# A change to a kernel

A Trainium2 kernel in raw Bass. Each change is traced through the code before it is run; then its result is given, and at the end why.

## The inputs

From the reference program:

~~~python
D_MODEL = 1024
BATCH = 1
SEQ = 256
DEPTH = 2
HEAD_DIM = 64
DIL_PAIRS = ((128, 1), (512, 4), (2048, 16))
N_DIL_GROUPS = len(DIL_PAIRS)
DIL_HEADS_PER_GROUP = 4
DIL_HEADS = N_DIL_GROUPS * DIL_HEADS_PER_GROUP
SB_HEADS = 4
DIL_WIDTH = DIL_HEADS * HEAD_DIM
SB_WIDTH = SB_HEADS * HEAD_DIM
DIL_OUT_WIDTH = DIL_HEADS_PER_GROUP * HEAD_DIM
N_BRANCHES = 2
IN_COLS = 3 * DIL_WIDTH + 3 * SB_WIDTH + N_BRANCHES * D_MODEL
D_FF = 2816
CONV_WIDTH = 3
ROPE_THETA = 500000.0
ROPE_DIM = HEAD_DIM // 4
Q_BLOCK = 128
NORM_EPS = 1e-5
MAX_POS_OFFSET = 4096
MASK_VALUE = -1e30
CHUNK = 64
N_MEM = 256
EPS = 1e-6
NEG_INF = -1e30
H_A = 8
DH_A = 64
D_LAT = 128
H_IDX = 8
DH_IDX = 64
TOPK_MAX = 256
H_B = 4
DH_B = 64
H_C = 16
H_C_KV = 2
G_C = H_C // H_C_KV
DH_C = 64
WINDOW = 128
WIN_CHUNKS = WINDOW // CHUNK
BAND = (WIN_CHUNKS + 1) * CHUNK
H_X = 4
DH_X = 64
D_FF_2 = 4 * D_MODEL
N_BUCKETS = 32
MAX_DIST = 1024
H_BIAS = H_A + H_B + H_C
N_EVEN = (DEPTH + 1) // 2
N_ODD = DEPTH // 2
def setup_inputs(seed=0):
    out = dict(first_inputs(seed))
    for name, value in second_inputs(seed + 1).items():
        if name != "x":
            out[name + "_2"] = value
    return out
def setup_inputs(seed=0):
    import zlib
    import numpy as np
    out = dict(_drawn_inputs(seed))
    spreads = {}
    factors = {'od_sinks_2': 8.0}
    for name, (base, spread) in spreads.items():
        noise = np.random.default_rng([zlib.crc32(name.encode()), seed]).standard_normal(out[name].shape)
        drawn = base * np.exp(spread * noise) if base else spread * noise
        out[name] = __import__('jax').numpy.asarray(drawn.astype(out[name].dtype))
    for name, factor in factors.items():
        out[name] = (out[name] * factor).astype(out[name].dtype)
    return out
~~~

## The kernel

This version passes the check below. Parts that the changes do not touch are left out, as marked.

~~~python
from contextlib import ExitStack
import concourse.bass as bass
import numpy as np
from concourse import mybir
F32 = mybir.dt.float32
F32R = mybir.dt.float32r
BF16 = mybir.dt.bfloat16
I32 = mybir.dt.int32
ALU = mybir.AluOpType
ACT = mybir.ActivationFunctionType
AX = mybir.AxisListType
P = 128
# ... lines 13 to 16 left out
DEPTH = 2
# ... lines 18 to 68 left out
RAW = 3
# ... lines 70 to 106 left out
class Plan:
    def __init__(self):
        self.chunks = []
        self.jobs = {}
        self.landed = []
        self.slot_total = [0] * RAW
# ... lines 113 to 115 left out
    def job(self, key, pieces):
        ids = []
        for kc, n, srcs in pieces:
            s = len(self.chunks) % RAW
# ... lines 120 to 123 left out
        self.jobs[key] = ids
# ... lines 125 to 129 left out
def build_network(nc, a, out):
    plan = Plan()
# ... lines 132 to 175 left out
    for l in range(DEPTH):
# ... lines 177 to 202 left out
        plan.job(("wo", l), tall(a["xa_wo_2"][l], 0, 2))
# ... lines 204 to 206 left out
        def w1(b):
            plan.job(("w1", l, b), [(KD, MB, [(0, MB, rows(a["mlp_w1_2"][l], 0, KD, MB * b, MB))])])
        w1(0)
        w1(1)
        for b in range(NMB):
            if b + 2 < NMB:
                w1(b + 2)
# ... lines 214 to 233 left out
    with ExitStack() as ctx:
# ... lines 235 to 239 left out
        raw = sb("raw", [P, RAW, CH])
# ... lines 241 to 302 left out
        landed = [sem(f"landed{i}") for i in range(RAW)]
# ... lines 304 to 327 left out
        hi_done = sem("hi_done")
        lo_done = sem("lo_done")
        lo_pool = sem("lo_pool")
# ... lines 331 to 477 left out
                hs.append((lambda qt, i=i, b=b: qT[b:b + 64, i // 2, qt * P:qt * P + P],
                           lambda nk, kv=kv, b=b: qT[b:b + 64, 8 + kv, 0:nk], causal, band_of(i),
                           lambda s, kv=kv: proj[:, s, 1152 + HD * kv:1152 + HD * kv + HD], i, out_columns(i), False))
            return hs
        def cross_heads():
            hs = []
            for i in range(HX):
                b = half(i)
                hs.append((lambda qt, i=i, b=b: qT[b:b + 64, i // 2, qt * P:qt * P + P],
                           lambda nk, i=i, b=b: qT[b:b + 64, 2 + i // 2, 0:nk], lambda qt: SEQ, lambda qt, nk: None,
                           lambda s, i=i: kvn[:, s, 256 + HD * i:256 + HD * i + HD], i, lambda qt, i=i: (6 + qt, HD * i), False))
            return hs
        stages = []
        for l in range(DEPTH):
            stages.append((("dil", l), dilated_units()))
        for l in range(DEPTH):
            if l % 2 == 0:
                heads = even_heads() + dsa_heads()
            else:
                heads = odd_heads()
            us = [head_unit(qt, *h) for j in range(0, len(heads), 2) for qt in range(TT) for h in heads[j:j + 2]]
            stages.append((("even" if l % 2 == 0 else "odd", l), us))
            stages.append((("cross", l), [head_unit(qt, *h) for qt in range(TT) for h in cross_heads()]))
        first_unit, n_units = {}, 0
        units_of = {}
        for k, us in stages:
            for d in us:
                d["wide"] = us[-1]["w"] > SEQ
                d["deep"] = k[0] == "cross"
                d["joint"] = k[0] == "even" and d["slot"] < 2 * HB
                d["columns"] = k[0] == "odd"
            first_unit[k], units_of[k] = n_units, us
            n_units += len(us)
        copied_by = []
        n_copies = {"dve": 0, "act": 0}
        for k, us in stages:
            for i, d in enumerate(us):
                if d["wide"]:
                    eng = ("dve", "act")[i % 2] if i < len(us) - 1 else "dve"
                elif k[0] == "even":
                    eng = "act" if d["joint"] or d["qt"] else "dve"
                else:
                    eng = (("dve", "dve", "dve", "act") if d["deep"] else ("act", "dve", "dve", "dve"))[i // 2 % 4]
# ... lines 521 to 527 stand in the diff
            else:
                eng.wait_ge(lo_done, m + 1 - sum(k < m for k in low_by_pool))
        def wait_copied(eng, u):
            by, n = copied_by[u]
            eng.wait_ge(at_yd if by == "dve" else at_ya, n)
        x_after, total = {}, 0
        for key in [k for l in range(DEPTH) for k in (("mix", l), ("ffn", l))] + [("final", 0)] + \
                [k for l in range(DEPTH) for k in (("y2", l), ("yx", l), ("ym", l))]:
            total += 2 * TT if key[0] in ("yx", "final") else 3 if key[0] in ("y2", "ym") else 2
            x_after[key] = total
        def x_count(what, l=0):
            return x_after[what, l]
        by_columns = [k for l in range(DEPTH) for k in (("pa", l), ("down", l, NFB - 1))]
        by_columns += [("w2", l, NMB - 1) for l in range(DEPTH)]
        def wait_product(eng, key, tt, c=1):
            if c == 0 and key in by_columns:
                eng.wait_ge(cols_out, TT * by_columns.index(key) + tt + 1)
            else:
                eng.wait_ge(pe_out, 4 * plan.jobs[key][-1] + 3 + tt)
        def wait_cross_out(eng, l, tt, c):
            if tt == c == 1:
                eng.wait_ge(pe_out, 4 * plan.jobs["wo", l][0] + 4)
            else:
                eng.wait_ge(wo_out, 3 * l + 2 * tt + c + 1)
        def gate_bank(c, tt):
            return ((7, 6), (5, 4), (7, 5), (7, 7))[c][tt]
        def gates_taken(l, c, tt):
            return TT * (NGC * l + c) + tt + 1
        def heads_split(i, last):
            return {4: 15, 5: 15, 6: 15, 7: last}.get(i, 10 + i)
        def wait_turned(eng, n, f=1):
            eng.wait_ge(pe_out, 4 * n + 3 + f)
        def halves_of(b0):
            return ps[:, b0:b0 + 2, 0:SEQ], ps[:, b0:b0 + 2, SEQ:512]
        def two(t):
            return t.rearrange("p (f n) -> p f n", f=2)
        def row_at(key, l):
            return 1 + (l if key == "xf" else DEPTH + l)
        def step_bank(b):
            return 6 if b % 2 == 0 else 4
        def evs_act(l, what):
            return 12 * l + 2 * (what + 1)
        def evs_act2(l, what, j=0):
# ... lines 571 to 644 left out
            if key[0] == "xx":
                return (4, 5, 0, 1)[key[2]]
            return 4 + plan.groups[key] % 2
        def odd_heads_at(g):
            return o_nat[:, g // 2, 512 * (g % 2):512 * (g % 2) + 512]
        def odd_spread(g):
            at = (1024, 2560)[g % 2]
            return work[:, at:at + 512]
        def index_banks(key):
            _, _, qt, g = key
            t = qt * (HA // 2) + g
            return bank_of(key), (6, 7, 6, 7, 6, 7, 7, 7)[t]
        def group_ready(eng, key):
            eng.wait_ge(pe_grp, plan.groups[key] + 1)
        @block.sync
        def _(sp):
            sp.dma_start(ident, a["cst"][:, C_ID:C_ID + P]).then_inc(ident_in, 16)
            x_src = a["x"][0].rearrange("(t p) d -> p t d", p=P)
            first = plan.chunks[0][2][0][2]
            kh, h = KD // 4, HALF
            sp.dma_start(raw[:, 0, 0:512], first[:, 0, :]).then_inc(first_block_in, 16)
            sp.dma_start(x[:, :, 256:512], x_src[:, :, 256:512]).then_inc(x_mid_in, 16)
            sp.dma_start(raw[:, 0, 512:h], first[:, 1, :]).then_inc(first_half_in, 16)
            sp.dma_start(raw[:, 0, h:CH].rearrange("p (k n) -> p k n", k=kh), first[:, kh:2 * kh, :]).then_inc(landed[0], 16)
            sp.dma_start(x[:, :, 512:D], x_src[:, :, 512:D]).then_inc(x_rest_in, 16)
            second = plan.chunks[1][2][0][2]
            sp.dma_start(raw[:, 1, 0:h].rearrange("p (k n) -> p k n", k=kh), second[:, 0:kh, :]).then_inc(second_half_in, 16)
            sp.dma_start(raw[:, 1, h:CH].rearrange("p (k n) -> p k n", k=kh), second[:, kh:2 * kh, :]).then_inc(landed[1], 16)
            for n in range(2, NCH):
                kc, cols, srcs = plan.chunks[n]
                if n == RAW:
                    sp.dma_start(cst[:, P:], a["cst"][:, P:C_ONE]).then_inc(cst_in, 16)
                    sp.dma_start(sum_rows, a["cst"][:, C_ONE:]).then_inc(rows_in, 16)
                    sp.dma_start(conv_rows[0:6, :], a["conv_w"].rearrange("l i d -> (l i) d")).then_inc(rows_in, 16)
                    sp.dma_start(conv_rows[6:8, :], a["conv_b"]).then_inc(rows_in, 16)
                    sp.dma_start(work[0:NBUCKET, 3840:3840 + NBIAS], a["rel_bias_table_2"]).then_inc(rows_in, 16)
                    sp.dma_start(gain_rows[0:2, :], a["norm_ffn"]).then_inc(rows_in, 16)
                    sp.dma_start(gain_rows[2:14, :], a["norm_g_2"].rearrange("l i d -> (l i) d")).then_inc(rows_in, 16)
                    sp.dma_start(gain_rows[14:16, :], a["xa_mem_norm_2"]).then_inc(rows_in, 16)
                    sp.dma_start(gain_rows[16:17, :], a["norm_final"].unsqueeze(0)).then_inc(rows_in, 16)
                    sp.dma_start(pos_i[:], a["positions"].rearrange("a (t p) -> p (a t)", p=P),
                                 allow_slow_non_contiguous=True).then_inc(pos_in, 16)
# ... lines 687 to 692 stand in the diff
            out_dst = out[0].rearrange("(t p) d -> p t d", p=P)
            n_ym = x_count("ym", DEPTH - 1)
            sp.wait_ge(x_ready, n_ym - 2)
            sp.dma_start(out_dst[:, 0, :], x[:, 0, :]).then_inc(stored, 16)
            for c in range(2):
                sp.wait_ge(x_ready, n_ym - 1 + c)
                sp.dma_start(out_dst[:, 1, 512 * c:512 * c + 512], x[:, 1, 512 * c:512 * c + 512]).then_inc(stored, 16)
            sp.wait_ge(stored, 48)
        @block.gpsimd
        def _(pool):
            nc.gpsimd.memset(small[:, 0, :], -0.5).then_inc(power_set, 1)
            pool.wait_ge(power_set, 1)
            n_ss, n_mean = [0], [0]
            def root(key, n_sums, mean=False, src=None, dst=None):
                i = NORM[key]
                n_ss[0] += n_sums
                if mean:
                    n_mean[0] += 1
                    pool.wait_ge(mean_ready, n_mean[0])
                else:
                    pool.wait_ge(ss_ready, n_ss[0])
                src = ss[:, i, 0:TT] if src is None else src
                dst = rstd[:, i, 0:TT] if dst is None else dst
                nc.gpsimd.tensor_tensor(dst, src, small[:, 0, 0:src.shape[-1]], ALU.pow).then_inc(rstd_ready, 1)
            def split_low(m):
                n, h = divmod(m, 2)
                kc, cols, _ = plan.chunks[n]
                w = kc // 2 * cols
                pool.wait_ge(hi_done, m + 1)
                if m >= HL:
                    pool.wait_ge(pe_out, 2 * (m - HL + 1))
                nc.gpsimd.tensor_tensor(wlo[:, m % HL, 0:w], raw[:, n % RAW, h * w:h * w + w],
                                        whi[:, m % HL, 0:w].bitcast(F32), ALU.subtract).then_inc(lo_pool, 1)
            line = BAND_SKEW * (PITCH + 1) + PITCH
            def band_store():
                pool.dma_start(bass.AP(band_dram.tensor, 0, [[line, NBIAS], [PITCH + 1, BAND_SKEW], [1, PITCH]]),
                               band_rows.unsqueeze(1).to_broadcast([NBIAS, BAND_SKEW, PITCH])).then_inc(band_out, 16)
            def band_load(h0, n, i):
                at = BAND_SKEW * i
                src = bass.AP(band_dram.tensor, h0 * line + P - 1 - at, [[PITCH, BAND_SKEW], [line, n], [1, SEQ]])
                pool.dma_start(band[at:at + BAND_SKEW, 0:n, :], src).then_inc(band_in, 16)
            def spread_shares(l):
                pool.wait_ge(share_ready, l + 1)
# ... lines 736 to 778 left out
            nc.gpsimd.tensor_tensor(rstd[:, NORM["x2", 0], 0:TT], rstd[:, NORM["x2 alone", 0], 0:TT], rstd[:, NORM["final",], 0:TT],
                                    ALU.mult).then_inc(rstd_ready, 1)
            pool.dma_start(uk_nat, a["ev_a_w_uk_2"][0].rearrange("(b h) d l -> (h d) b l", h=2)).then_inc(small_w_in, 16)
            pool.dma_start(uv.rearrange("p (h d) -> p h d", h=HA), a["ev_a_w_uv_2"][0].rearrange("h l d -> l h d")).then_inc(small_w_in, 16)
            for l in range(DEPTH):
                if l > 0:
                    pool.wait_ge(x_ready, x_count("ym", l - 1))
                    pool.dma_start(gain_b[:], a["norm_g_2"][l, 1].partition_broadcast(P)).then_inc(gainb_in, 16)
                    root(("x2", l), 2)
                if l % 2 == 0:
                    root(("ckv", l), 2)
                    parts = [[o_nat[:, qt, c0:c0 + 512].rearrange("p (h d) -> p h d", d=P) for c0 in (512, 0)] for qt in range(TT)]
                    for qt, (o, t) in enumerate(parts):
                        pool.wait_ge(diff_taken, TT * (l // 2) + qt + 1)
                        nc.gpsimd.tensor_tensor(t, o, o, ALU.mult).then_inc(diff_sq, 1)
                    for qt, (o, t) in enumerate(parts):
                        n = TT * (l // 2) + qt + 1
                        total, r = small[:, 2 + qt, 0:HB], small[:, 4 + qt, 0:HB]
                        pool.wait_ge(diff_sum, n)
                        nc.gpsimd.tensor_tensor(r, total, small[:, 0, 0:HB], ALU.pow).then_inc(diff_step, 1)
                        pool.wait_ge(diff_step, n)
                        nc.gpsimd.tensor_tensor(o, o, r.unsqueeze(2).to_broadcast([P, HB, P]), ALU.mult).then_inc(diff_ready, 1)
                else:
                    n_odd = HG * (l // 2)
                    def spread_weights(g):
                        pool.wait_ge(weights_ready, 2 * (l // 2) + g // 2 + 1)
                        if g >= 2:
                            pool.wait_ge(pe_grp, plan.groups["o2", l, g - 2] + 1)
                        nc.gpsimd.tensor_copy(odd_spread(g).rearrange("p (t h d) -> p t h d", t=TT, h=HG),
                                              rden[:, :, HG * g:HG * g + HG].unsqueeze(3).to_broadcast([P, TT, HG, HD])).then_inc(shares_spread, 1)
                    spread_weights(0)
                    spread_weights(1)
                    for g in range(2):
                        blk = slice(2 * g, 2 * g + 2)
                        pool.wait_ge(heads_hi, n_odd + g + 1)
                        nc.gpsimd.tensor_tensor(mlo[:, blk, :], two(odd_heads_at(g)), mhi[:, blk, :].bitcast(F32), ALU.subtract).then_inc(heads_lo, 1)
                    spread_weights(2)
                    spread_weights(3)
                for k, key in enumerate(("y2", "yx", "ym")):
                    if key == "ym" and l + 1 < DEPTH:
                        pool.dma_start(o_nat[:], a["mem_2"][0].rearrange("(t p) d -> p t d", p=P)).then_inc(mem_in, 16)
                        for i in range(BAND_LOADS):
                            pool.wait_ge(m_lo, NMB * l + i + 4)
# ... lines 822 to 827 stand in the diff
                    elif key == "ym" and l == DEPTH - 1:
                        i = NORM[key, l]
                        for tt in range(TT):
                            root((key, l), 2, True, ss[:, i, tt:tt + 1], rstd[:, i, tt:tt + 1])
                        break
                    else:
                        root((key, l), 4, True)
                    pool.wait_ge(x_ready, x_count(key, l))
                    if k < 2:
                        pool.dma_start(gain_b[:], a["norm_g_2"][l, 3 + 2 * k].partition_broadcast(P)).then_inc(gainb_in, 16)
                        if key == "yx":
                            for h in range(2):
                                split_low(2 * plan.jobs["w1", l, 1][0] + h)
                        root((("xx", "xm")[k], l), 2, k == 0)
        @block.tensor
        def _(pe):
            def half_chunk(n, h, hi, lo, k0, outs, first, final, stream=None, at=(0, 0), middle=None):
                kc, cols, _ = plan.chunks[n]
                kh, m = kc // 2, 2 * n + h
                if stream:
                    place = stream["place"]((k0 + (h + 1) * kh - 1) // 2)
                    stream["need"](place)
                wait_lo(pe, m)
                wh = whi[:, m % HL, 0:kh * cols].rearrange("p (k n) -> p k n", k=kh)
                wl = wlo[:, m % HL, 0:kh * cols].rearrange("p (k n) -> p k n", k=kh)
                for tt in range(TT):
                    rows_ = slice(tt * P, tt * P + P)
                    for k in range(kh):
                        kx = k0 + h * kh + k
                        for c0, w, bank in outs[tt]:
                            o = ps[:, bank, at[tt]:at[tt] + w]
                            nc.tensor.matmul(o, hi[:, kx, rows_], wh[:, k, c0:c0 + w], start=first and h == 0 and k == 0 and (tt == 0 or at[1] == 0),
                                             stop=False)
                        for c0, w, bank in outs[tt]:
                            o = ps[:, bank, at[tt]:at[tt] + w]
                            nc.tensor.matmul(o, hi[:, kx, rows_], wl[:, k, c0:c0 + w], start=False, stop=False)
                        for c0, w, bank in outs[tt]:
                            o = ps[:, bank, at[tt]:at[tt] + w]
                            mm = nc.tensor.matmul(o, lo[:, kx, rows_], wh[:, k, c0:c0 + w], start=False,
                                                  stop=final and h == 1 and k == kh - 1 and (tt == 1 or at[1] == 0))
                    mm.then_inc(pe_out, 1)
                    if middle and tt == 0:
# ... lines 870 to 1316 left out
            for l in range(DEPTH):
# ... lines 1318 to 1466 left out
                def query(tt, gs):
                    n = plan.jobs["wq", l][0]
                    for g in gs:
                        m = 2 * n + g // 2
                        if tt == 0:
                            if g % 2 == 0:
                                wait_lo(pe, m)
                            sxx["need"](g)
                        wh, wl = (w[:, m % HL, :].rearrange("p (k n) -> p k n", k=KD // 2) for w in (whi, wlo))
                        o = ps[:, 6 + tt, 0:SEQ]
                        rows_ = slice(tt * P, tt * P + P)
                        for k in (2 * g, 2 * g + 1):
                            nc.tensor.matmul(o, mhi[:, k, rows_], wh[:, k % 4, :], start=k == 0, stop=False)
                            m0 = nc.tensor.matmul(o, mhi[:, k, rows_], wl[:, k % 4, :], start=False, stop=False)
                            m1 = nc.tensor.matmul(o, mlo[:, k, rows_], wh[:, k % 4, :], start=False, stop=k == KD - 1)
                        if tt == 0:
                            sxx["turn_to"](g + 2)
                            if g == 3:
                                m1.then_inc(q_out, 1)
                        elif g % 2:
                            m0.then_inc(pe_out, 1)
                            m1.then_inc(pe_out, 1)
# ... lines 1489 to 1491 left out
                def cross_out(tt, c):
                    n = plan.jobs["wo", l][0]
# ... lines 1494 to 1511 left out
                def first_up():
# ... lines 1513 to 1515 left out
                    def weights(step, g):
                        m = 2 * plan.jobs["w1", l, step][0] + g // 2
# ... lines 1518 to 1528 left out
                                nc.tensor.matmul(both, wh[:, k % 4, f * P:f * P + P], act2[:, k, :, rows_], start=k == 0 and tt == 0, stop=False)
                    def low_weights(step, g):
                        m, (_, wl) = weights(step, g)
                        if g % 2 == 0:
                            wait_lo(pe, m)
                        for f in range(2):
                            top = ps[:, step_bank(step) + f, 0:SEQ]
                            for k in (2 * g, 2 * g + 1):
                                mm = nc.tensor.matmul(top, wl[:, k % 4, f * P:f * P + P], act2[:, k, 0], start=False, stop=k == KD - 1)
                            if g % 2:
                                mm.then_inc(pe_out, 1)
                    for g in range(3):
                        turn_to(0, g)
                    spare(2, 7)
                    high(0, 0, 0)
                    high(1, 0, 0, (0,))
                    turn_to(0, 3)
                    high(0, 0, 1)
                    high(1, 0, 0, (1,))
                    high(1, 0, 1)
                    high(0, 0, 2)
                    turn_to(1, 0)
                    high(1, 0, 2)
                    high(0, 0, 3)
                    turn_to(1, 1)
                    high(1, 0, 3)
                    for g in range(4):
                        high(0, 1, g)
                        if g < 2:
                            turn_to(1, g + 2)
                        low_weights(0, g)
                        high(1, 1, g)
                    for g in range(4):
                        low_weights(1, g)
                query(0, range(4))
                pe.wait_ge(ev_act, evs_act2(l, "k"))
                turn_blocks(("qkx", l, 0), [kvn[:, tt, b * P:(b + 1) * P] for b in range(2) for tt in range(TT)])
                query(1, (0, 1))
                turn_query(0)
                query(1, (2,))
                pe.wait_ge(grp_dve, plan.by_number[plan.groups["qkx", l, 0]][2])
                pe.wait_ge(grp_act, plan.by_number[plan.groups["qkx", l, 1]][1])
                scores, turn, values = attention_steps(("cross", l))
# ... lines 1572 to 1579 stand in the diff
                scores(4)
                scores(6)
                both_of(turn, 1)
                both_of(values, 0)
                both_of(turn, 2)
                both_of(values, 1)
                both_of(turn, 3)
                both_of(values, 2)
                turn_cross(0)
                both_of(values, 3)
                pe.wait_ge(grp_dve, plan.by_number[plan.groups["ox", l, 0]][2])
                cross_out(0, 0)
                turn_cross(1)
                cross_out(0, 1)
                pe.wait_ge(grp_dve, plan.by_number[plan.groups["ox", l, 1]][2])
                cross_out(1, 0)
                cross_out(1, 1)
                first_up()
                spread_row("xm", l)
                for b in range(NMB):
                    if b + 2 < NMB:
                        pe.wait_ge(m_sum, NMB * l + b + 1)
                        turned_chunk(plan.jobs["w1", l, b + 2][0], step_bank(b + 2))
                    pe.wait_ge(m_lo, NMB * l + b + 1)
                    if b == NMB - 2 and l + 1 < DEPTH:
                        pe.wait_ge(m_sum, NMB * (l + 1))
                        sm = memory_stream(l + 1)
                        sm["turn_to"](1)
                    if b == NMB - 1 and l + 1 < DEPTH:
                        sm["turn_to"](3)
                    tall_job(("w2", l, b), mhi, mlo, 2 * (b % 4), lambda tt, c: yb(tt, c), b == 0, b == NMB - 1)
        @block.scalar
        def _(act):
            n_split = [0]
            n_link = [0]
            def link(ins):
                n_link[0] += 1
                ins.then_inc(act_chain, 1)
                act.wait_ge(act_chain, n_link[0])
            def split_half(m_last):
                while n_split[0] <= min(m_last, 2 * NCH - 1):
                    m = n_split[0]
                    n, h = divmod(m, 2)
                    kc, cols, _ = plan.chunks[n]
                    w = kc // 2 * cols
                    if m == 0:
                        act.wait_ge(first_half_in, 16)
                        nc.scalar.copy(whi[:, 0, 512:w], raw[:, 0, 512:w]).then_inc(hi_done, 1)
                        n_split[0] += 1
                        continue
                    elif m == 2:
                        act.wait_ge(second_half_in, 16)
                    elif h == 0 or m in (1, 3):
                        act.wait_ge(landed[n % RAW], plan.landed[n])
                    if m >= HL:
                        act.wait_ge(pe_out, 2 * (m - HL + 1))
                    nc.scalar.copy(whi[:, m % HL, 0:w], raw[:, n % RAW, h * w:h * w + w]).then_inc(hi_done, 1)
                    n_split[0] += 1
# ... lines 1638 to 1831 left out
            for l in range(DEPTH):
# ... lines 1833 to 1922 left out
                        nc.scalar.copy(blocks(mhi, 2 * g), odd_heads_at(g)).then_inc(heads_hi, 1)
                    n0 = 2 * plan.jobs["out2", l, 0][0]
                    def odd_between(i):
                        last_product(i)
                        if i == 18:
                            sink_share(0)
                        if i in ODD_SPLITS:
                            split_half(n0 + 2 + ODD_SPLITS.index(i))
                        if i in ODD_TAKEN:
                            take_heads(ODD_TAKEN[i])
                        if i == 29:
                            heads_high(0)
                        if i == 32:
                            sink_share(1)
                        if i == 34:
                            heads_high(1)
                    split_half(n0 + 1)
                    attention(("odd", l), each=odd_between)
                    take_heads(3)
                    heads_high(2)
                    heads_high(3)
                    split_half(n0 + 4)
                g0, g1, g2, g3 = O2_GROUPS[l % 2]
                n0 = 2 * plan.jobs["out2", l, 0][0]
                if even:
                    split_half(n0)
                    stream_hi("o2", l, mhi, gs=(g1,), col=sub_col)
                    split_half(n0 + 2)
                    stream_hi("o2", l, mhi, gs=(g2,))
                    split_half(n0 + 4)
                    stream_hi("o2", l, mhi, gs=(g3,))
                split_half(n0 + 7)
                squares(lambda c: ("out2", l, c), "y2", l, y2b, (0,))
                split_half(n0 + 10)
                squares(lambda c: ("out2", l, c), "y2", l, y2b, (1,))
                split_half(n0 + 11)
                stream_hi("xx", l, mhi, row=gain_row["xx", l], gs=(0, 1, 2))
                stream_hi("xx", l, mhi, row=gain_row["xx", l], gs=(3,))
                act.wait_ge(x_ready, x_count("y2", l))
                nc.scalar.activation(junk_act[:, 0:2, :].rearrange("p i n -> p (i n)"), x[:, 1, :], ACT.Square, scale=D ** -0.5,
                                     accum_out=ss[:, NORM["xx", l], 1:2]).then_inc(ss_ready, 1)
                memory_product(l, "k", 2)
                split_half(n0 + 12)
# ... lines 1966 to 1976 stand in the diff
                    act.wait_ge(at_t, u + 1)
                    act.wait_ge(at_x, u - 3)
                    s = d["slot"]
                    nc.scalar.activation(step_of(1536, u, d), scores_of(u, d), ACT.Exp, scale=-1.0,
                                         bias=low[:, d["qt"], s:s + 1], accum_out=den[:, d["qt"], s:s + 1]).then_inc(at_e, 1)
                split_half(n0 + 14)
                act.wait_ge(at_x, u0 + 8)
                act.wait_ge(at_o, u0 + 2)
                nc.scalar.copy(values_of(u0 + 6, us[6], True), turned_pair(u0 + 6, us[6])).then_inc(at_ya, 1)
                def cross_hi(tt):
                    key = ("ox", l, tt)
                    group_ready(act, key)
                    nc.scalar.copy(mhi[:, 0:2, tt * P:tt * P + P], ps[:, bank_of(key), 0:SEQ].rearrange("p (b n) -> p b n", b=2)).then_inc(grp_act, 1)
                def cross_square(tt, c):
                    wait_cross_out(act, l, tt, c)
                    at = 2 * c + tt
                    nc.scalar.activation(junk_act[:, at, :], ps[:, yxb(tt, c), :], ACT.Square, scale=D ** -0.5,
                                         accum_out=ss[:, NORM["yx", l], at:at + 1]).then_inc(ss_ready, 1)
                def up_hi(tt, g):
                    key, row = ("xm", l, tt, g), gain_row["xm", l]
                    group_ready(act, key)
                    for b in range(2):
                        ins = nc.scalar.activation(ahi[:, 2 * g + b, tt * P:tt * P + P], ps[:, bank_of(key), b * P:b * P + P], ACT.Copy,
                                                   scale=gains[:, 2 * g + b, row:row + 1])
                    ins.then_inc(grp_act, 1)
                cross_hi(0)
                split_half(n0 + 15)
                cross_hi(1)
                cross_square(0, 0)
                cross_square(0, 1)
                cross_square(1, 0)
                split_half(n0 + 16)
                up_hi(0, 0)
                cross_square(1, 1)
                for g in (1, 2, 3):
                    up_hi(0, g)
                split_half(n0 + 17)
                for g in range(4):
                    up_hi(1, g)
                split_half(n0 + 18)
                for b in range(NMB):
                    g, m = NMB * l + b, 2 * plan.jobs["w1", l, b][0]
# ... lines 2019 to 2039 left out
        def _(dve):
# ... lines 2041 to 2051 left out
            def split_half(m_last):
                while n_split[0] <= min(m_last, 2 * NCH - 1):
                    m = n_split[0]
                    if m in low_by_pool:
                        n_split[0] += 1
                        continue
                    n, h = divmod(m, 2)
                    kc, cols, _ = plan.chunks[n]
                    w = kc // 2 * cols
                    dve.wait_ge(hi_done, m + 1)
                    if m == 0:
                        nc.vector.tensor_tensor(wlo[:, 0, 512:w], raw[:, 0, 512:w], whi[:, 0, 512:w].bitcast(F32), ALU.subtract).then_inc(lo_done, 1)
                        n_split[0] += 1
                        continue
                    nc.vector.tensor_tensor(wlo[:, m % HL, 0:w], raw[:, n % RAW, h * w:h * w + w],
                                            whi[:, m % HL, 0:w].bitcast(F32), ALU.subtract).then_inc(lo_done, 1)
                    n_split[0] += 1
# ... lines 2069 to 2517 left out
            for l in range(DEPTH):
# ... lines 2519 to 2695 left out
                            sink_args(0)
                        if i == 20:
                            weights(0)
                        if i == 30:
                            sink_args(1)
                        if i in ODD_SCALED:
                            scale_heads(ODD_SCALED[i])
                        if i == 35:
                            weights(1)
                        if i in ODD_LOWS:
                            split_half(n0 + 1 + ODD_LOWS.index(i))
                    n0 = 2 * plan.jobs["out2", l, 0][0]
                    split_half(n0)
                    attention(("odd", l), each=odd_between)
                g0, g1, g2, g3 = O2_GROUPS[l % 2]
                n0 = 2 * plan.jobs["out2", l, 0][0]
                if even:
                    stream_lo("o2", l, mhi, mlo, gs=(g1,), col=sub_col)
                    for qt in range(TT):
                        norm_out(("even", l), 4 * HB + 2 * qt, HA, heads_of(o_nat, qt, 0, HA), 4 * HB + 2 * HA)
                    split_half(n0 + 2)
                    stream_lo("o2", l, mhi, mlo, gs=(g2,))
                    split_half(n0 + 4)
                    stream_lo("o2", l, mhi, mlo, gs=(g3,))
                else:
                    for g in (2, 3):
                        scale_heads(g)
                    for g in (2, 3):
                        heads_low(g)
                    split_half(n0 + 4)
                split_half(n0 + 7)
                def before_second():
                    split_half(n0 + 10)
                add_normed("y2", l, [("out2", l, 0), ("out2", l, 1)], None, y2b, before_second)
                stream_lo("xx", l, mhi, mlo, row=gain_row["xx", l], gs=(0,))
                split_half(n0 + 11)
                stream_lo("xx", l, mhi, mlo, row=gain_row["xx", l], gs=(1, 2, 3))
                squares(("xx", l), lambda tt: x[:, tt, :], D, (0,))
                n_sq[0] += 1
                dve.wait_ge(ss_ready, n_sq[0])
                t = ss[:, NORM["xx", l], 1:2]
                nc.vector.tensor_scalar(t, t, EPS2, None, ALU.add).then_inc(mean_ready, 1)
# ... lines 2738 to 2744 stand in the diff
                    dve.wait_ge(at_s, u + 2)
                    nc.vector.tensor_reduce(low[:, d["qt"], d["slot"]:d["slot"] + 2], scores_pair(u), AX.X, ALU.min).then_inc(at_t, 2)
                def copied(p):
                    u, d = u0 + 2 * p, us[2 * p]
                    dve.wait_ge(at_x, u + 2)
                    dve.wait_ge(at_o, u - 4)
                    nc.vector.tensor_copy(values_of(u, d, True), turned_pair(u, d)).then_inc(at_yd, 1)
                def query_out():
# ... lines 2753 to 2758 stand in the diff
                                            ALU.mult).then_inc(grp_dve, 1)
                def cross_lo(tt):
                    key = ("ox", l, tt)
                    hi_ready(key)
                    at = slice(tt * P, tt * P + P)
                    nc.vector.tensor_tensor(mlo[:, 0:2, at], group_bank(key)[:, 0:SEQ].rearrange("p (b n) -> p b n", b=2),
                                            mhi[:, 0:2, at].bitcast(F32), ALU.subtract).then_inc(grp_dve, 1)
                n_gain[0] += 1
                first_square = n_sq[0]
                n_sq[0] += 4
                norm = NORM["yx", l]
                def gain(tt, c):
                    wait_cross_out(dve, l, tt, c)
                    dve.wait_ge(ss_ready, first_square + 2 * tt + c + 1)
                    cs = slice(512 * c, 512 * c + 512)
                    return mark(nc.vector.tensor_tensor(ystep[:, tt, cs], ps[:, yxb(tt, c), :], gain_b[:, cs], ALU.mult))
                def mean(tt):
                    dve.wait_ge(ss_ready, first_square + 2 * tt + 2)
                    nc.vector.scalar_tensor_tensor(out=ss[:, norm, tt:tt + 1], in0=ss[:, norm, tt:tt + 1], scalar=EPS2,
                                                   in1=ss[:, norm, TT + tt:TT + tt + 1], op0=ALU.add, op1=ALU.add).then_inc(mean_ready, 1)
                def add(tt, c):
                    cs = slice(512 * c, 512 * c + 512)
                    nc.vector.scalar_tensor_tensor(out=x[:, tt, cs], in0=ystep[:, tt, cs], scalar=rstd[:, norm, tt:tt + 1],
                                                   in1=x[:, tt, cs], op0=ALU.mult, op1=ALU.add).then_inc(x_ready, 1)
                def up_lo(tt, g):
                    key, row = ("xm", l, tt, g), gain_row["xm", l]
                    hi_ready(key)
                    for b in range(2):
                        ins = nc.vector.scalar_tensor_tensor(out=alo[:, 2 * g + b, tt * P:tt * P + P], in0=group_bank(key)[:, b * P:b * P + P],
                                                             scalar=gains[:, 2 * g + b, row:row + 1],
# ... lines 2789 to 2796 stand in the diff
                copied(1)
                copied(2)
                norm_out(("cross", l), 0, HX, heads_of(o_nat, 0, 0, HX), HX)
                split_half(n0 + 14)
                cross_lo(0)
                norm_out(("cross", l), HX, HX, heads_of(o_nat, 1, 0, HX), TT * HX)
                split_half(n0 + 15)
                cross_lo(1)
                dve.wait_ge(gainb_in, 16 * n_gain[0])
                gain(0, 0)
                mean(0)
                n = gain(0, 1)
                dve.wait_ge(rstd_ready, rs_count["yx", l])
                after(n)
                add(0, 0)
                add(0, 1)
                gain(1, 0)
                up_lo(0, 0)
                mean(1)
                n = gain(1, 1)
                for g in (1, 2, 3):
                    up_lo(0, g)
                    if g > 1:
                        if g == 2:
                            dve.wait_ge(rstd_ready, rs_count["yx second", l])
                            after(n)
                        add(1, g - 2)
                for g in range(4):
                    up_lo(1, g)
                split_half(n0 + 17)
                dve.wait_ge(x_ready, x_count("yx", l))
                squares(("xm", l), lambda tt: x[:, tt, :], D)
                split_half(n0 + 18)
                for b in range(NMB):
                    g, n = NMB * l + b, plan.jobs["w1", l, b][0]
                    split_half(2 * n + 4)
                    dve.wait_ge(m_low, g + 1)
                    nc.vector.tensor_tensor(two(up_a), halves_of(step_bank(b))[0], two(low_part), ALU.add).then_inc(m_sum, 1)
                    if b == 0:
                        split_half(2 * n + 5)
                    dve.wait_ge(row_ready, row_at("xm", l))
                    dve.wait_ge(m_sum, g + 1)
# ... lines 2839 to 2877 left out
~~~

## The check

Each version is built for the chip and then run in the instruction-level simulator with its race detector on. The run must end, and the outputs must be finite and agree with the reference within bounds. A version can fail by a data race, a semaphore race, a deadlock, NaN or inf, wrong values, a read of memory that it has not written, or a refusal by the build. The simulator fills memory that was never written with NaN and refuses most reads of bytes that still belong to an earlier tile. The race detector takes semaphore waits and drains, with what follows from them, as order. Queue order serves between TensorE's matmuls and transposes, except in the row-tile case below; on another engine it does not order a compute instruction's write after an earlier compute instruction's read, whatever the distance. It also counts as data races, when nothing orders them, two engines on one PSUM bank and 32-partition quadrant, reads included; two matmuls from different row tiles of one tiling mode into one bank and quadrant; and two Pool instructions in which different Q7 cores both read or both write the same 16 partitions, the cores being counted from each operand's start partition. A wait on an engine's compute instruction covers its earlier compute instructions. Most reads of SBUF or PSUM bytes last written under another tensor's name are refused, padding included.

## Change 1, to the kernel above

~~~diff
--- before.py
+++ after.py
@@ -521,7 +521,8 @@
                 n_copies[eng] += d["wide"] or i % 2 == 0
                 copied_by.append((eng, n_copies[eng]))
         n_joint = 2 * HB * TT // 2
-        low_by_pool = sorted([2 * plan.jobs["w1", l, 1][0] + h for l in range(DEPTH) for h in range(2)])
+        low_by_pool = sorted([2 * plan.jobs["w1", l, 1][0] + h for l in range(DEPTH) for h in range(2)] +
+                             [2 * plan.jobs["wo", l][0] + 1 for l in range(DEPTH)])
         def wait_lo(eng, m):
             if m in low_by_pool:
                 eng.wait_ge(lo_pool, low_by_pool.index(m) + 1)
@@ -687,6 +688,8 @@
                 if n >= RAW:
                     sp.wait_ge(hi_done, 2 * (n - RAW + 1))
                     wait_lo(sp, 2 * (n - RAW) + 1)
+                    if 2 * (n - RAW) + 1 in low_by_pool:
+                        wait_lo(sp, 2 * (n - RAW))
                 dst = raw[:, n % RAW, 0:kc * cols].rearrange("p (k n) -> p k n", k=kc)
                 for c0, w, src in srcs:
                     sp.dma_start(dst[:, :, c0:c0 + w], src).then_inc(landed[n % RAW], 16)
@@ -822,6 +825,7 @@
                             band_load(HA + HB, HC, i)
                         root(("mem", l + 1), 2)
                     if key == "yx":
+                        split_low(2 * plan.jobs["wo", l][0] + 1)
                         i = NORM[key, l]
                         for tt in range(TT):
                             root((key, l), 2, True, ss[:, i, tt:tt + 1], rstd[:, i, tt:tt + 1])
@@ -1572,8 +1576,8 @@
                 def both_of(step, p):
                     step(2 * p)
                 scores(0)
+                query(1, (3,))
                 scores(2)
-                query(1, (3,))
                 turn_query(1)
                 both_of(turn, 0)
                 pe.wait_ge(grp_dve, plan.by_number[plan.groups["qkx", l, 2]][2])
@@ -1966,11 +1970,11 @@
                 act.wait_ge(rstd_ready, rs_count["xx", l])
                 act.wait_ge(q_out, l + 1)
                 nc.scalar.activation(proj[:, 0, 0:256], ps[:, 6, 0:256], ACT.Copy, scale=rstd[:, NORM["xx", l], 0:1]).then_inc(q0_ready, 1)
-                split_half(n0 + 13)
                 key = ("qkx", l, 1)
                 group_ready(act, key)
                 nc.scalar.activation(qT[:, 0:2, 0:P], ps[:, bank_of(key), 0:SEQ].rearrange("p (b n) -> p b n", b=2), ACT.Copy,
                                      scale=-SCALE).then_inc(grp_act, 1)
+                split_half(n0 + 13)
                 us, u0 = units_of["cross", l], first_unit["cross", l]
                 for i, d in enumerate(us):
                     u = u0 + i
@@ -2738,7 +2742,7 @@
                 key = ("qkx", l, 0)
                 group_ready(dve, key)
                 nc.vector.tensor_copy(blocks(qT, 2), group_bank(key)).then_inc(grp_dve, 1)
-                split_half(n0 + 13)
+                split_half(n0 + 12)
                 us, u0 = units_of["cross", l], first_unit["cross", l]
                 def lows(p):
                     u, d = u0 + 2 * p, us[2 * p]
@@ -2753,6 +2757,7 @@
                     dve.wait_ge(rstd_ready, rs_count["xx", l])
                     wait_turned(dve, plan.jobs["wq", l][0])
                     nc.vector.tensor_scalar(proj[:, 1, 0:256], ps[:, 7, 0:256], rstd[:, NORM["xx", l], 1:2], None, ALU.mult).then_inc(q1_ready, 1)
+                def query_turned():
                     key = ("qkx", l, 2)
                     group_ready(dve, key)
                     nc.vector.tensor_scalar(qT[:, 0:2, P:SEQ], group_bank(key)[:, 0:SEQ].rearrange("p (b n) -> p b n", b=2), -SCALE, None,
@@ -2789,8 +2794,9 @@
                                                              in1=ahi[:, 2 * g + b, tt * P:tt * P + P].bitcast(F32), op0=ALU.mult, op1=ALU.subtract)
                     ins.then_inc(grp_dve, 1)
                 lows(0)
+                query_out()
                 lows(1)
-                query_out()
+                query_turned()
                 copied(0)
                 lows(2)
                 lows(3)
~~~

### Trace

1. The hunks, in order.
- `low_by_pool` gains `2 * wo + 1` for each layer; this changes the index for `lo_pool` and the subtraction for `lo_done`.
- SP: one extra `wait_lo` for half 0 before a `raw` slot is refilled.
- Pool: `split_low(2*wo+1)` before the "yx" roots; reads `raw`, `whi`, writes `wlo`.
- PE: `query(1, (3,))` (PSUM bank 7) moves ahead of `scores(2)`.
- ACT: `split_half(n0 + 13)` moves behind the qkx 1 copy into `qT`.
- DVE: the split stops at `n0 + 12`.
- DVE: `query_out` is cut in two; the bank 7 read goes between `lows(0)` and `lows(1)`, and the `qT` write (`query_turned`) follows `lows(1)`.

2. Which half is it? The schedules put wq at n0+10 and n0+11, wo at n0+12 and n0+13, and w1 blocks 0 and 1 at n0+14..15 and n0+16..17. The new member is therefore n0+13. The sorted list per layer is 13, 16, 17, so `lo_pool` targets are 1, 2, 3 and then 4, 5, 6. Pool issues the wo half at the head of "yx" and the two w1 halves at the end of the same iteration. The orders agree in both layers.

3. Does the `lo_done` count still match? DVE skips m in `low_by_pool`. Later `split_half(n0 + 14)` steps over 13 and does 14. In layer 0 the target for 14 is n0+15 minus one member below it, and DVE has issued exactly n0+14 increments. After 16 and 17 are skipped, m = 18 expects n0+19-3 = n0+16, again the number issued. The counts agree.

4. Does the Pool write collide in `wlo`? `split_low` waits `hi_done` >= n0+14, so `whi` and the landed `raw` are visible. It then waits `pe_out` for half m-HL, whose PE reader waited for its low writer, so the earlier DVE write is ordered too. The next writer of the slot waits `pe_out` for m. Operands are SBUF tensors starting at partition 0, legal on Pool, and each Q7 core keeps its own partitions.

5. Is `raw` released too early? For the chunk wo+3, old `wait_lo(sp, 2*(n-RAW)+1)` covered both DVE halves; the new one is met by Pool alone. The added `wait_lo(sp, 2*(n-RAW))` covers n0+12 on DVE. For w1 block 1 both waits are on `lo_pool` and are consistent.

6. Does PE see both low halves of wo? The body of `cross_out` is left out. If it waits only for half 1, could half 0 be unordered? PE waits for `grp_dve` of qkx 2, incremented by DVE after `split_half(n0 + 12)`, so half 0 is ordered regardless. Half 1 depends on a `wait_lo` in the unprinted body, and that function picks `lo_pool` by itself.

7. Is there a cycle? PE runs `query(1,(0,1))`, `turn_query(0)`, `query(1,(2,))`, then waits for qkx 0 and 1. ACT copies qkx 1 before split n0+13, so that split does not hold PE. The split needs `pe_out` for an older half; the former placement before the qkx 1 copy means its demand was already satisfiable without `query(1,(3,))`. ACT then starts the Exp loop. Pool reaches its split after the "xx" root, whose sums do not need wo.

8. DVE against PE: `lows(0)` needs `at_s` from `scores(0)`. `query_out` needs `wait_turned`, `pe_out` >= 4n+4, given by `query(1,(3,))`, now directly after `scores(0)`. `lows(1)` needs `scores(2)`, which follows without needing `q1_ready`. `turn_query(1)` needs the `proj` write, done by then. `query_turned` needs that turn; `copied(0)` needs `turn(0)`, which PE issues before waiting on qkx 2. `turn(0)` takes Exp of units 0 and 1, released by `lows(0)`. No edge goes backwards.

9. DVE now reads bank 7 while PE may run `scores(2)`. Is that a bank conflict? The Trainium skill's PSUM page says any two engines on one bank and quadrant collide. The score banks are not printed. In the passing order, bank 7 held the open sum of g 0..2 across `scores(2)`, and a starting matmul there would have cleared its written bits or mixed its values. `scores(2)` therefore avoids bank 7. `scores(4)` and `scores(6)` still come after `turn_query(1)` and the qkx 2 wait.

10. Does moving the query break its sum? g=3 uses `start` false and `stop` at k=7, after g=2 in queue order; its weights were awaited in the tt=0 pass. `grp_dve` keeps its order qkx 0, qkx 2, ox, and `qT[:, 0:2, P:SEQ]` is read only after PE's qkx 2 wait.

11. Weighing: no certain fault appears. The riskiest access is the bank 7 read beside `scores(2)`, closed by the previously open accumulation there; next is the Pool half of wo, whose reader wait is unprinted. A pass is forecast.

Verdict before the run: it passes the check (chance of passing: 86 in 100).

### Result

The version passed the check. It also gave the right result on a Trainium2 chip.

## Why change 1 passed

A near version failed with a data race:

~~~text
RaceCondition: Single-core race (core 0)
WRITE(raw) without proper synchronization with prior op READ(raw) which is DVE instruction #971, but this WRITE is only synchronized with DVE instructions through #969. The current op is SDMA packets on HWDGE queue of SP (qSPDynamicHW) engines 0,1,2,3,4,5,6,7,8,9,10,11,12,13,14,15 (#156 on engine 0).
Prior Instruction I-13624 : DVE TensorTensor wait:S[hi_done]>=275 out=[dt.float32r@wlo_set+2048:[[4096, 128], [1, 1024]]] in=[dt.float32@raw_set+4096:[[6144, 128], [1, 1024]], dt.float32@whi_set+2048:[[4096, 128], [1, 1024]]] op=AluOpType.subtract  update:S[lo_done]++1
[cut]
~~~

From that version to this one:

~~~diff
--- before.py
+++ after.py
@@ -689,4 +689,6 @@
                     sp.wait_ge(hi_done, 2 * (n - RAW + 1))
                     wait_lo(sp, 2 * (n - RAW) + 1)
+                    if 2 * (n - RAW) + 1 in low_by_pool:
+                        wait_lo(sp, 2 * (n - RAW))
                 dst = raw[:, n % RAW, 0:kc * cols].rearrange("p (k n) -> p k n", k=kc)
                 for c0, w, src in srcs:
~~~

The easiest place to break it is the refill of a `raw` slot. `low_by_pool` now holds `2 * plan.jobs["wo", l][0] + 1`, so the low halves of the wo chunk are made by two engines: DVE subtracts half 0 and Pool subtracts half 1. For the chunk three later, `wait_lo(sp, 2 * (n - RAW) + 1)` now waits only on `lo_pool`. Pool does not wait for DVE's subtraction of half 0.

The added `wait_lo(sp, 2 * (n - RAW))` supplies the missing `lo_done` wait.

The near version lacks exactly that wait and the `if` that guards it. Its message names a DVE subtraction with `hi_done` >= 275, so m = 274, half 0 of chunk 137. Slot 137 % 3 = 2 matches `raw_set+4096` with slots of 2048 elements. An SP DMA overwrites that read, and DVE #971 is beyond the #969 that the DMA is ordered with. Chunk 137 must be a wo chunk: the added wait acts only where half 1 is in `low_by_pool`, and of those chunks only wo has a half 0 that DVE reads.

The rule comes from the check and the message: a write must be ordered after each earlier read on another engine. Before the change DVE did both halves, so the wait on half 1 also covered half 0.

The trace in hindsight. The forecast was right. Step 5 decided it: it named both waits and who meets each. Recounted: the `lo_done` targets n0+14 for m = n0+14 and n0+16 for m = n0+18 hold, as does 4n+4 for `wait_turned`. Step 2's position of wo rests on the split schedule, since the job lines are left out; m = 274, an even half, is consistent with it. Step 6 relied on the unprinted body of `cross_out`, and step 9 inferred the banks of `scores(2)` from the earlier open sum in bank 7. The pass settles both doubts for the simulator; the right result on the chip is a separate observation.

To carry over. When half of a buffer's readers move to another engine, check every wait that frees that buffer: a wait on the last half covers the first while one engine does both, but not when another engine does the last half without having waited for the first, so here each engine needs its own wait.
